# A change to a kernel

A Trainium2 kernel in Tile. Each change is traced through the code before it is run; then its result is given, and at the end why.

## The inputs

From the reference program:

~~~python
D_MODEL = 1024
BATCH = 1
SEQ = 512
DEPTH = 2
PLE_DIM = 256
GRID_W = 64
EPS = 1e-6
ROPE_THETA = 10000.0
HA = 4
DH_A = 64
DV_A = 2 * DH_A
WIDTH_A = HA * DV_A
QBLK = 128
CB = 512
CONV_W = 31
HC = 8
DC = 64
WIDTH_C = HC * DC
NA_KR = 8
NA_KC = 16
D_FF = int(math.ceil(8 * D_MODEL / 3 / 256) * 256)
COLS = [
    HA * 2 * DH_A,
    HA * 2 * DH_A,
    WIDTH_A,
    2 * CB,
    WIDTH_C,
    WIDTH_C,
    WIDTH_C,
    3 * D_MODEL,
]
SPLITS = list(np.cumsum(COLS)[:-1].tolist())
D_IN = int(sum(COLS))
kernel_name = "hybrid_diffattn_conformer_natten_block"
_drawn_inputs = setup_inputs
def setup_inputs(seed: int = 0) -> dict:
    key = jax.random.key(seed)
    ks = iter(jax.random.split(key, 32))
    L, D = DEPTH, D_MODEL
    def nrm(shape, scale):
        return jax.random.normal(next(ks), shape, jnp.float32) * scale
    def gain(shape):
        return 1.0 + nrm(shape, 0.02)
    return {
        "x": nrm((BATCH, SEQ, D), 1.0),
        "p": nrm((DEPTH, BATCH, SEQ, PLE_DIM), 1.0),
        "norm_mix": gain((L, D)),
        "w_in": nrm((L, D, D_IN), D ** -0.5),
        "lam_q1": nrm((L, DH_A), 0.1),
        "lam_k1": nrm((L, DH_A), 0.1),
        "lam_q2": nrm((L, DH_A), 0.1),
        "lam_k2": nrm((L, DH_A), 0.1),
        "subln_g": gain((L, DV_A)),
        "conv_w": nrm((L, CONV_W, 1, CB), CONV_W ** -0.5),
        "conv_b": nrm((L, CB), 0.02),
        "cln_g": gain((L, CB)),
        "cln_b": nrm((L, CB), 0.02),
        "rpb": nrm((L, HC, 2 * NA_KR - 1, 2 * NA_KC - 1), 0.02),
        "w_br_a": nrm((L, WIDTH_A, D), WIDTH_A ** -0.5),
        "w_br_b": nrm((L, CB, D), CB ** -0.5),
        "w_br_c": nrm((L, WIDTH_C, D), WIDTH_C ** -0.5),
        "w_o": nrm((L, D, D), D ** -0.5),
        "norm_ffn": gain((L, D)),
        "w_ffn_gate": nrm((L, D, D_FF), D ** -0.5),
        "w_ffn_up": nrm((L, D, D_FF), D ** -0.5),
        "w_ffn_down": nrm((L, D_FF, D), D_FF ** -0.5),
        "norm_ple": gain((L, D)),
        "w_ple_in": nrm((L, PLE_DIM, D), PLE_DIM ** -0.5),
        "w_ple_gate": nrm((L, D, D), D ** -0.5),
        "norm_final": gain((D,)),
    }
def setup_inputs(seed=0):
    import zlib
    import numpy as np
    out = dict(_drawn_inputs(seed))
    spreads = {}
    factors = {'norm_mix': 2.743,
     'subln_g': 5.781,
     'conv_b': 3.297,
     'cln_g': 5.805,
     'cln_b': 6.187,
     'rpb': 8.0,
     'norm_ffn': 3.454,
     'norm_ple': 8.0,
     'norm_final': 2.804}
    for name, (base, spread) in spreads.items():
        noise = np.random.default_rng([zlib.crc32(name.encode()), seed]).standard_normal(out[name].shape)
        drawn = base * np.exp(spread * noise) if base else spread * noise
        out[name] = __import__('jax').numpy.asarray(drawn.astype(out[name].dtype))
    for name, factor in factors.items():
        out[name] = (out[name] * factor).astype(out[name].dtype)
    return out
~~~

## The kernel

This version passes the check below. Parts that the changes do not touch are left out, as marked.

~~~python
import math
import numpy as np
import concourse.bass as bass
import concourse.bacc as bacc
import concourse.tile as tile
from concourse import mybir
from concourse.bass_utils import run_bass_kernel_spmd
from concourse.masks import make_identity
F32 = mybir.dt.float32
F32R = mybir.dt.float32r
I32 = mybir.dt.int32
AF = mybir.ActivationFunctionType
ALU = mybir.AluOpType
AX = mybir.AxisListType
PSUM = bass.MemoryType.PSUM
DRAM = bass.MemoryType.DRAM
P = 128
L = 2
S = 512
GW = 64
GR = 8
D = 1024
KD = 8
HA = 4
HC = 8
CB = 512
CON3W = 31
HALO = CON3W // 2
NA_KR = 8
NA_KC = 16
NW = 256
KEY0 = (0, 64, 192, 256)
PLE = 256
DFF = 2816
NFB = DFF // P
PARTS = (range(0, 8), range(8, 15), range(15, 22))
EPS = 1e-6
OFF_QA, OFF_KA, OFF_VA, OFF_GLU = 0, 512, 1024, 1536
OFF_QC, OFF_KC, OFF_VC, OFF_G = 2560, 3072, 3584, 4096
FILL = -1.0e30
PAR_L = 8 + 8 + 8 + 1 + 4 + 4 + 4 + 4 * CON3W
PAR = L * PAR_L + 8
WARM = 8
BG = dict(glu=2, natten=1, values=3, diff=1, gatec=3, branchc=3, seven=2, merge=2)
FIRST = (["v"] * 4 + ["pt"] * 2 + ["y", "b"], ["y"] * 5 + ["pt"] * 2 + ["b"])
EARLY = 6
QUARTERS = (2, 4, 6)
ORDER = (0, 2, 4, 6, 1, 3, 5, 7)
GAP = 144
BACC = dict(dynamic_dma_scratch_size=1024)
def lam_init(i):
    return 0.8 - 0.6 * math.exp(-0.3 * i)
class Net:
    def __init__(self, nc, tc, a):
        self.nc, self.tc, self.a = nc, tc, a
        self.uid = 0
        self.phase = "pre"
        self.act_set = None
        self.act_now = []
        self.act_prev = []
        self.live = []
        self.queue = []
# ... lines 63 to 65 left out
        self.chunks = 0
        self.col = self.rb = self.xin = None
    def run(self, gen):
        e = [self.now, gen, self.phase]
        self.live.append(e)
        self.step(e)
        return e
    def step(self, e):
        ph, self.phase = self.phase, e[2]
        try:
            e[0] = self.now + next(e[1])
            e[2] = self.phase
        except StopIteration:
            self.live.remove(e)
        self.phase = ph
    def tick(self):
        self.now += 1
        for e in list(self.live):
            while e in self.live and e[0] <= self.now:
                self.step(e)
        if self.queue and max(self.free, self.queue[0][0]) <= self.now:
            _, gen, ph, gap = self.queue.pop(0)
            self.free = self.now + gap
            old, self.phase = self.phase, ph
            self.run(gen)
            self.phase = old
    def later(self, gen, delay, gap):
        self.queue.append((self.now + delay, gen, self.phase, gap))
    def drain(self, e):
        while e in self.live:
            self.step(e)
    def chunk(self):
        self.chunks += 1
        if self.chunks % 4 == 0:
            self.tick()
    def ready(self, fn):
        if self.rb is not None:
            fn()
        else:
            self.wait.append((self.phase, fn))
    def nm(self, s):
        self.uid += 1
        return f"{self.phase}_{s}_{self.uid}"
    def sb(self, tag, shape, dt=F32, bufs=None):
        return self.pool.tile(shape, dt, name=self.nm(tag), tag=tag, bufs=bufs or self.bufs[tag])
    def parts_of(self, tag, shape, n, dt=F32):
        t = self.sb(tag, [P, n, *shape], dt)
        return [t[:, k] for k in range(n)]
    def ps(self, tag, shape=(P, 512), dt=F32):
        return self.psum.tile(list(shape), dt, name=self.nm(tag), tag=tag, bufs=self.pbufs[tag])
    def act(self, out, in_, func, table=None, **kw):
        i = self.nc.scalar.activation(out, in_, func, **kw)
        if table is not None:
            if table != self.act_set:
                self.act_prev, self.act_now, self.act_set = self.act_now, [], table
            for q in self.act_prev:
                self.tc.add_manual_dep(
                    i.ins, q,
                    mybir.DependencyInfo(mybir.DependencyClass.NoSync, mybir.DependencyReason.DATA),
                    reason="table",
                )
            self.act_now.append(i.ins.name)
        return i
    def tt(self, out, a, b, op):
        return self.nc.vector.tensor_tensor(out, a, b, op)
    def stt(self, out, a, s, b, op0, op1):
        return self.nc.vector.scalar_tensor_tensor(out, a, s, b, op0, op1)
    def split(self, hi, lo, src):
        self.act(hi, src, AF.Copy)
        return self.tt(lo, src, hi.bitcast(F32), ALU.subtract)
    def weights(self, ap, n):
        with self.tc.high_priority(offset=min(self.w_ahead, self.tc.cur_priority - self.p0)):
            raw = self.sb("wr", [P, 1024])
            hi = self.sb("wh", [P, 1024], F32R)
            lo = self.sb("wl", [P, 1024], F32R)
            self.nc.sync.dma_start(raw[:, :n], ap[:, :n])
            self.low = self.split(hi[:, :n], lo[:, :n], raw[:, :n])
        return hi, lo
    def mm3(self, out, wh, wl, ah, al, first, last, **kw):
        mm = self.nc.tensor.matmul
        mm(out, wh, ah, start=first, stop=False, **kw)
        mm(out, wh, al, start=False, stop=False, **kw)
        mm(out, wl, ah, start=False, stop=last, **kw)
    def gemm(self, out, ap, acts, first=True, last=True):
        n = len(acts)
        for o in range(0, n, 8):
            c = min(8, n - o)
            wh, wl = self.weights(ap[:, o * P:(o + c) * P], c * P)
            for k in range(c):
                s = slice(k * P, (k + 1) * P)
                h = self.halves(acts[o + k])
                self.mm3(out, wh[:, s], wl[:, s], h[0], h[1],
                         first and o + k == 0, last and o + k == n - 1)
                self.chunk()
    def pair(self, outs, aps, acts):
        n = len(acts)
        ws = [self.weights(ap, n * P) for ap in aps]
        for ks in (range(n - 1), (n - 1,)):
            for out, (wh, wl) in zip(outs, ws):
                for k in ks:
                    s = slice(k * P, (k + 1) * P)
                    self.mm3(out, wh[:, s], wl[:, s], *self.halves(acts[k]), k == 0, k == n - 1)
                    self.chunk()
    def norm(self, sq, n, waits, done, spread=True, eps=None):
        nc = self.nc
        yield waits[0]
        st = self.ps("tr", (P, 4, P))
        for c in range(4):
            nc.tensor.transpose(st[:, c, :], sq[:, c * P:(c + 1) * P], self.ident)
        with self.tc.high_priority(offset=min(200, self.tc.cur_priority - self.p0) if n == D and self.p0 is not None else 0):
            sm = self.sb("sm", [P, 4])
            nc.vector.tensor_reduce(out=sm, in_=st, op=ALU.add, axis=AX.X)
            ms = self.sb("sm", [P, 4])
            if eps is None:
                nc.vector.tensor_scalar(ms, sm, 1.0 / n, EPS, ALU.mult, ALU.add)
            else:
                self.stt(ms, sm, 1.0 / n, eps, ALU.mult, ALU.add)
            col = self.sb("rc", [P, 4])
            nc.gpsimd.tensor_tensor(col, ms, self.power, ALU.pow)
        yield waits[1]
        bc = self.ps("tr", (P, 4, P))
        for c in range(4):
            nc.tensor.transpose(bc[:, c, :], col[:, c:c + 1].to_broadcast([P, P]), self.ident)
        bc = bc.rearrange("p a b -> p (a b)")
        done(col, self.spread(bc) if spread else bc)
    def rows(self, col, rb):
        self.col, self.rb = col, rb
        wait, self.wait = self.wait, []
        for ph, fn in wait:
            old, self.phase = self.phase, ph
            fn()
            self.phase = old
        if self.xin:
            self.renorm = self.run(self.scaled(self.xin))
            self.xin = None
    def scaled(self, xs):
        for k, x in enumerate(xs):
            yield 1
            self.tt(x, x, self.rb, ALU.mult)
            self.nc.sync.dma_start(self.hx[k], x)
            self.hs.append(self.operand(x, self.par(self.i, "mix", k), "h"))
    def main_norm(self, sq, waits=(2, 2), x=None):
        self.col = self.rb = None
        self.xin, self.hs = x, []
        self.run(self.norm(sq, D, waits, self.rows))
    def spread(self, bc):
        r = self.sb("rb", [P, 512])
        self.act(r, bc, AF.Copy)
        return r
    def operand(self, x, g, h):
        if h == "b":
            h = self.sb(h, [P, 512], F32R), self.sb(h, [P, 512], F32R)
        elif isinstance(h, str):
            h = self.sb(h, [P, 2, 512], F32R)
        hi, lo = self.halves(h)
        self.act(hi, x, AF.Copy, scale=g)
        self.low_x = self.stt(lo, x, g, hi.bitcast(F32), ALU.mult, ALU.subtract)
        return h
    def halves(self, h):
        return h if isinstance(h, tuple) else (h[:, 0, :], h[:, 1, :])
    def norm_chunk(self, k, x, g, tag, st, n=512):
        if k == KD - 1:
            self.sumsq(k, x, st)
        if n < 512:
            tag = tuple(a[:, :n] for a in self.halves(self.sb(tag, [P, 2, 512], F32R)))
        h = self.operand(x[:, :n], g, tag)
        if k < KD - 1:
            self.sumsq(k, x, st)
        return h
    def sumsq(self, k, x, st):
        if k == 0:
            st.append(self.sb("ss", [P, 512]))
            self.act(st[0], x, AF.Square)
        else:
            q = self.sb("t", [P, 512])
            self.act(q, x, AF.Square)
            self.tt(st[0], st[0], q, ALU.add)
    def build(self):
        nc, tc, a = self.nc, self.tc, self.a
        self.bufs = dict(wr=3, wh=3, wl=3, h=8, qk=2, kh=2, v=4, pt=2, y=5, z=5, x=4, t=7, rp=4,
                         e=4, a=3, r=2, rb=1, ss=1, sm=8, rc=4, b=2, s=8)
        self.bg, self.w_ahead = BG, 400
        self.pbufs = dict(mm=3, sc=2, tr=2, av=1)
        with tc.tile_pool(name="sb", bufs=1) as self.pool, \
                tc.tile_pool(name="ps", bufs=1, space=PSUM) as self.psum, \
                tc.tile_pool(name="dr", bufs=1, space=DRAM) as dram:
            xs = dram.tile([KD, P, 512], F32, name="xs")
            self.hx = dram.tile([KD, P, 512], F32, name="hx")
            self.pis = dram.tile([KD, P, 512], F32, name="pis")
# ... lines 255 to 260 left out
    def opening(self):
        nc, a = self.nc, self.a
        self.p0 = None
        self.parts = self.sb("par", [P, PAR], bufs=1)
        self.small()
        xc = [t for _ in range(KD // 2) for t in self.parts_of("x", [512], 2)]
# ... lines 267 to 273 left out
        for _ in range(WARM):
            nc.tensor.matmul(warm, self.zero_r, self.zero_r[:, None, :].to_broadcast([P, 4, P]),
                             start=True, stop=True)
        his = [t[:, o:o + 512] for t in [self.sb("y", [P, 1024], F32R) for _ in range(4)]
               for o in (0, 512)]
# ... lines 279 to 281 left out
        h, st = [], []
        self.i, self.phase = 0, "glu"
        for k in range(KD):
            if k:
                nc.sync.dma_start(xc[k], a["xT"][k])
                nc.sync.dma_start(raws[k], a["w_0"][k])
            if k == 3:
                nc.sync.dma_start(self.parts, a["par"])
            hi, lo = his[k], los[k]
            if k == 0:
# ... lines 292 to 311 left out
    def opening_products(self, hi, lo, ah, al):
        mm = self.nc.tensor.matmul
        cols = [slice(m * P, m * P + P) for m in range(len(self.first))]
        for m, ps in enumerate(self.first):
            mm(ps, hi[:, cols[m]], ah, start=True, stop=False)
            if m == 0:
                mm(ps, lo[:, cols[m]], ah, start=False, stop=False)
        for m, ps in enumerate(self.first):
            mm(ps, hi[:, cols[m]], al, start=False, stop=False)
        for m, ps in enumerate(self.first[1:], 1):
            mm(ps, lo[:, cols[m]], ah, start=False, stop=False)
    def small(self):
        for tag in ("ident", "ones"):
            self.sb(tag, [P, P], bufs=1)
        for tag in ("onesr", "zeror"):
            self.sb(tag, [P, P], F32R, bufs=1)
        for tag, n in (("b", 2 * NW), ("s", 10), ("sm", 8), ("rc", 4)):
            self.sb(tag, [P, n])
        for tag, n in (("lam", 2 * L), ("nlam", L), ("subg", L), ("power", 4)):
            self.sb(tag, [P, n], bufs=1)
        self.sb("gap", [P, GAP], bufs=1)
    def par(self, i, name, k=0):
        off = {"mix": 0, "ffn": 8, "ple": 16, "sub": 24, "cb": 25, "lg": 29, "lb": 33, "cw": 37}
        c = L * PAR_L + k if name == "fin" else i * PAR_L + off[name] + k
        return self.parts[:, c:c + 1]
# ... lines 337 to 349 left out
    def lambdas(self):
# ... lines 351 to 362 left out
        for i in range(L):
            v = self.nlam[:, i:i + 1]
            nc.vector.tensor_scalar(v, v, lam_init(i), -1.0, ALU.add, ALU.mult)
            nc.vector.tensor_scalar(self.subg[:, i:i + 1], self.par(i, "sub"),
                                    1.0 - lam_init(i), None, ALU.mult)
    def layer(self, i, h, xsrc, xs):
        self.i, self.h = i, h
        zs, cs = [], []
        self.todo = self.taps(zs, cs)
        self.glu(zs)
        if i == 0:
            self.lambdas()
        yc, ya, yb = [], [], []
        sn, sd = {}, {}
        self.natten_in(0, sn, yc)
        self.drain(self.renorm)
        self.h = self.hs
        self.natten_v(sn)
        last = self.glu_last(zs)
        self.natten_in(1, sn, yc)
        next(last)
        self.natten_in(2, sn, yc)
        next(last)
        self.natten_in(3, sn, yc)
        acc, gb = [], []
        self.diff_in(0, sd, ya)
        self.diff_v(0, sd)
        self.diff_in(1, sd, ya)
        self.gate_c(acc, 0)
        self.diff_in(2, sd, ya)
        self.diff_v(1, sd)
        self.diff_in(3, sd, ya)
        four = []
        for m in range(1, KD):
            self.gate_c(acc, m)
            if m in (2, 4, 6):
                four.append(self.quarters(self.loaded_pair(m // 2 - 1), self.h, m // 2 - 1))
        for g in acc:
            self.act(g, g, AF.Sigmoid, table="sigmoid")
        self.branch_c(acc, yc)
        four.append(self.quarters(self.loaded_pair(3), self.h, 3))
        self.merge(ya, yb, acc, cs, four)
        pairs = self.inputs()
        for n in range(4):
            self.input_block(pairs, n)
        mg = self.merged(acc)
        ws = self.pair_weights(4)
        x, h = self.w_o(mg, xsrc)
        self.input_pair(ws, pairs, 4)
        h = self.ffn(h, x)
        return self.ple(h, x, xs, self.inputs())
    def proj(self, col0, tag="mm"):
        if self.first:
            return self.first.pop(0)
        ps = self.ps(tag)
        self.gemm(ps, self.a["w_in"][self.i, col0 // P], self.h)
        return ps
    def glu(self, zs):
        self.phase = "glu"
        if not self.first:
            self.first = [self.ps("mm") for _ in range(2)]
            self.pair(self.first, [self.a["w_in"][self.i, (OFF_GLU + o) // P] for o in (CB, 0)], self.h)
        nc = self.nc
        for j in range(3):
            sg, ta = self.sb("t", [P, 512]), self.sb("t", [P, 512])
            z = self.sb("z", [P, GW + 2 * HALO, GR])
            zs.append(z)
            pg = self.proj(OFF_GLU + CB + j * P, "sc" if self.i == 0 and j == 2 else "mm")
            def gate(pg=pg, sg=sg):
                self.tt(sg, pg, self.rb, ALU.mult)
                self.act(sg, sg, AF.Sigmoid, table="sigmoid")
            self.ready(gate)
            pa = self.proj(OFF_GLU + j * P)
            def value(j=j, pa=pa, sg=sg, ta=ta, z=z):
                self.tt(ta, pa, self.rb, ALU.mult)
                zc = self.gated(z, ta, sg)
                if j:
                    self.background(zc, self.bg["glu"])
            self.ready(value)
    def gated(self, z, a, g):
        nc = self.nc
        zc = self.tt(z[:, HALO:HALO + GW, :].rearrange("p a b -> p (a b)"), a, g, ALU.mult)
        nc.vector.memset(z[:, 0:HALO, 0:1], 0.0)
        nc.vector.memset(z[:, HALO + GW:, GR - 1:GR], 0.0)
        nc.vector.tensor_copy(z[:, 0:HALO, 1:GR], z[:, GW:GW + HALO, 0:GR - 1])
        nc.vector.tensor_copy(z[:, HALO + GW:, 0:GR - 1], z[:, HALO:2 * HALO, 1:GR])
        return zc
    def glu_last(self, zs):
        self.phase = "glu"
        sg = self.sb("t", [P, 512])
        z = self.sb("z", [P, GW + 2 * HALO, GR])
        self.act(sg, self.proj(OFF_GLU + CB + 3 * P), AF.Sigmoid, table="sigmoid")
        yield
        self.phase = "glu"
        self.gated(z, self.proj(OFF_GLU + 3 * P), sg)
        zs.append(z)
        yield
    def taps(self, zs, cs):
        for j, z in enumerate(zs):
            zf = z.rearrange("p a b -> p (a b)")
            c = self.sb("z", [P, 512])
            cs.append(c)
            for d in range(CON3W):
                w = self.par(self.i, "cw", j * CON3W + d)
                src = zf[:, d * GR:d * GR + 512]
                if d == 0:
                    yield self.nc.vector.tensor_scalar(c, src, w, self.par(self.i, "cb", j),
                                                       ALU.mult, ALU.add)
                else:
                    yield self.stt(c, src, w, c, ALU.mult, ALU.add)
    def background(self, after, n):
        ph, self.phase = self.phase, "conv"
        for _ in range(n):
            i = next(self.todo, None)
            if i is not None:
                self.tc.add_manual_dep(
                    i.ins, after.ins.name,
                    mybir.DependencyInfo(mybir.DependencyClass.NoSync, mybir.DependencyReason.DATA),
                    reason="background")
        self.phase = ph
    def conv(self, cs, ys):
        self.phase = "conv"
        nc, i = self.nc, self.i
        for _ in self.todo:
            pass
        sm = self.sb("ss", [P, 512])
        self.tt(sm, cs[0], cs[1], ALU.add)
        self.tt(sm, sm, cs[2], ALU.add)
        self.tt(sm, sm, cs[3], ALU.add)
        hi, lo = self.parts_of("z", [512], 2, F32R)
        self.split(hi, lo, sm)
        yield 2
        mu = self.ps("tr")
        nc.tensor.matmul(mu, self.ones_r, hi, start=True, stop=False)
        nc.tensor.matmul(mu, self.ones_r, lo, start=False, stop=True)
        st = []
        for j, c in enumerate(cs):
            self.stt(c, mu, -1.0 / CB, c, ALU.mult, ALU.add)
            self.sumsq(j, c, st)
        def done(col, rb):
            for j, c in enumerate(cs):
                self.tt(c, c, rb, ALU.mult)
                sg = self.sb("t", [P, 512])
                self.act(sg, c, AF.Sigmoid, table="sigmoid",
                         scale=self.par(i, "lg", j), bias=self.par(i, "lb", j))
                self.nc.vector.tensor_scalar(c, c, self.par(i, "lg", j), self.par(i, "lb", j),
                                             ALU.mult, ALU.add)
                y = self.sb("z", [P, 2, 512], F32R)
                self.tt(c, c, sg, ALU.mult)
                self.split(y[:, 0, :], y[:, 1, :], c)
                ys.append(y)
        yield from self.norm(st[0], CB, (3, 1), done)
    def values(self, ap, parts):
        mm = self.nc.tensor.matmul
        accs = [self.ps("mm", (P, 2, 256)) for _ in range(2)]
        for o in range(0, KD, 4):
            wh, wl = self.weights(ap[:, o * 256:(o + 4) * 256], 1024)
            both = [(k, t) for k in range(o, o + 4) for t in range(4)]
            if o == 0:
                both.sort(key=lambda kt: kt[1] // 2)
            for n, (k, t) in enumerate(both):
                s = slice((k - o) * 256, (k - o + 1) * 256)
                out = accs[t // 2][:, t % 2, :]
                ts = slice(t * P, (t + 1) * P)
                mm(out, self.h[k][:, 0, ts], wh[:, s], start=k == 0 and t % 2 == 0,
                   stop=False, skip_group_check=True)
                mm(out, self.h[k][:, 0, ts], wl[:, s], start=False, stop=False,
                   skip_group_check=True)
                mm(out, self.h[k][:, 1, ts], wh[:, s], start=False,
                   stop=k == KD - 1 and t % 2 == 1, skip_group_check=True)
                if n % 2:
                    self.chunk()
        vs = []
        for acc in accs:
            v = self.sb("v", [P, 2, 512], F32R)
            for t in range(2):
                for hi, lo, a in parts(v[:, t], acc[:, t]):
                    self.split(hi, lo, a)
            vs.append(v)
        return vs
    def natten_in(self, pr, st, ys):
        self.phase = "natten"
        st4 = self.sb("qk", [P, 4, 512], F32R)
        k2 = self.sb("x", [P, 2, 512], F32R)
        for s, off in enumerate((OFF_QC, OFF_KC)):
            ps = self.proj(off + pr * P)
            f = 1.0 if s else 0.125
            nat, low = self.sb("kh", [P, 512], F32R), self.sb("t", [P, 512], F32R)
            if pr == 0:
                t = low.bitcast(F32)
                self.stt(t, ps, f, self.rb, ALU.mult, ALU.mult)
                ps, f = t, 1.0
            self.act(nat, ps, AF.Copy, scale=f)
            self.background(self.stt(low, ps, f, nat.bitcast(F32), ALU.mult, ALU.subtract),
                            self.bg["natten"])
            self.stack(nat, low, st4[:, 2 * s:2 * s + 2], k2 if s else None)
        ys.append(self.sb("y", [P, 2, 512], F32R))
        for n in range(4):
            self.later(self.natten_unit(pr, n // 2, n % 2, st4, k2, st, ys[pr]), 6 if pr == 3 else 5 if pr else 10, 1)
    def stack(self, nat, low, one, two):
        for n, part in enumerate((nat, low)):
            for st, r in ((one, 64 * n), (two, 64 - 64 * n)):
                for u in range(2):
                    if st is not None:
                        self.nc.sync.dma_start(st[r:r + 64, u].bitcast(F32),
                                               part[64 * u:64 * u + 64].bitcast(F32))
    def natten_v(self, st):
        self.phase = "natten"
        mm = self.nc.tensor.matmul
        accs = [self.ps(t) for t in ("mm", "mm", "av", "sc")]
        for o in range(0, KD, 2):
            wh, wl = self.weights(self.a["w_vc"][self.i][:, o * 512:(o + 2) * 512], 1024)
            self.background(self.low, self.bg["values"])
            for k in (o, o + 1):
                s = slice((k - o) * 512, (k - o + 1) * 512)
# ... lines 578 to 657 left out
    def gate_c(self, acc, m):
        self.phase = "gatec"
        ps = self.proj(OFF_G + 2 * D + m * P)
        if m % 2 == 0:
            acc += self.parts_of("x", [512], 2)
        self.background(self.act(acc[m], ps, AF.Copy), self.bg["gatec"])
    def branch_c(self, acc, ys):
        self.phase = "branchc"
        for m in range(KD):
            ps = self.ps("mm")
            self.gemm(ps, self.a["w_br_c"][self.i, m], ys)
            self.background(self.tt(acc[m], acc[m], ps, ALU.mult), self.bg["branchc"])
    def merge(self, ya, yb, acc, cs, four):
        self.halfs, self.sevens = 0, 0
        self.sums = [t for _ in range(2) for t in self.parts_of("qk", [1024], 2)]
        gs = [], []
        pairs = [self.gate_pair(n // 4, n % 4 * 2, four,
                                (("mm", "mm", "mm"), ("sc", "sc", "av"))[n % 2], gs[n // 4], n == 0)
                 for n in range(8)]
        conv = None
        def go(*ns):
            for n in ns:
                if n < 8:
                    self.phase = "gate" + "ab"[n // 4]
                    next(pairs[n], None)
        go(0, 0, 0, 0)
        for n in range(8):
            go(n + 1, n, n + 1, n, n + 1)
            if n == 4:
                conv = self.run(self.conv(cs, yb))
            for m in ((), (0, 1), (2, 3), (4, 5), (6, 7), (), (), ())[n]:
                self.branch("a", ya, acc, gs[0], m)
            if n == 6:
                self.drain(conv)
            for m in ((), (), (), (), (), (), (0, 1), (2, 3, 4, 5, 6, 7))[n]:
                self.branch("b", yb, acc, gs[1], m)
    def branch(self, name, ys, acc, gs, m):
        self.phase = "merge" + name
        if m % 2 == 0:
            self.both = self.weights(self.a["w_br_" + name][self.i, m // 2], 1024)
        wh, wl = self.both
        pb = self.ps("tr")
        for k, y in enumerate(ys):
            c = slice((m % 2 * 4 + k) * P, (m % 2 * 4 + k + 1) * P)
            self.mm3(pb, wh[:, c], wl[:, c], *self.halves(y), k == 0, k == 3)
            self.chunk()
        self.tt(gs[m], gs[m], pb, ALU.mult)
        self.background(self.tt(acc[m], acc[m], gs[m], ALU.add), self.bg["merge"])
    def merged(self, acc):
        out = []
        for m in range(KD):
            mg = self.sb("y" if m < 5 else "v", [P, 2, 512], F32R)
            self.split(mg[:, 0, :], mg[:, 1, :], acc[m])
            out.append(mg)
        return out
    def scores(self, out, st4, k2, u, qs, ks):
        for n, st in enumerate((st4[:, 2 + u], k2[:, u])):
            self.nc.tensor.matmul(out, st4[:, u, qs], st[:, ks], start=n == 0, stop=n == 1)
    def diff_in(self, head, st, ys):
        self.phase = "diff"
        if head == 0:
            st["tabs"] = []
            for t in range(2):
                c = self.sb("r", [P, 512])
                self.nc.sync.dma_start(c, self.a["rope"][t])
                st["tabs"].append(c)
        st4 = self.sb("qk", [P, 4, 512], F32R)
        k2 = self.sb("x", [P, 2, 512], F32R)
        for s, off in enumerate((OFF_QA, OFF_KA)):
            ps = self.proj(off + head * P)
            raw, rot = self.sb("rp", [P, 512]), self.sb("rp", [P, 512])
            self.act(raw, ps, AF.Copy, scale=1.0 if s else 0.125)
            for b in range(4):
                o = b ^ 1
                self.nc.sync.dma_start(rot[32 * b:32 * b + 32], raw[32 * o:32 * o + 32])
            self.background(self.tt(raw, raw, st["tabs"][0], ALU.mult), self.bg["diff"])
            self.tt(rot, rot, st["tabs"][1], ALU.mult)
            self.tt(raw, raw, rot, ALU.add)
            nat, low = self.sb("kh", [P, 512], F32R), raw.bitcast(F32R)
            self.split(nat, low, raw)
            self.stack(nat, low, st4[:, 2 * s:2 * s + 2], k2 if s else None)
        box = dict(s0=self.sb("sm", [P, 4]))
        for qt in range(4):
            self.later(self.diff_unit(head, qt, st4, k2, st, box, ys), 6 if head else 7, 2)
    def diff_v(self, g, st):
        self.phase = "diff"
        st["v", g] = self.values(self.a["w_va"][self.i, g], lambda v, a: ((v[:, 0:256], v[:, 256:512], a),))
    def diff_unit(self, head, qt, st4, k2, st, box, ys):
# ... lines 746 to 776 left out
        eps = self.sb("sm", [P, 4])
        self.stt(eps, box["s0"], EPS, box["s0"], ALU.mult, ALU.mult)
        o = self.sb("t", [P, 512])
        sq = self.sb("ss", [P, 512])
        self.act(sq, av, AF.Square)
        self.act(o, av, AF.Copy, scale=self.subg[:, i:i + 1])
        def done(col, bc):
            self.tt(o, o, bc, ALU.mult)
            y = self.sb("y", [P, 2, 512], F32R)
            self.split(y[:, 0, :], y[:, 1, :], o)
            ys.append(y)
        yield from self.norm(sq, P, (1, 2), done, spread=False, eps=eps)
# ... lines 789 to 806 left out
    def w_o(self, mg, xsrc):
        self.phase = "wo"
        xs, h, st, self.four = [], [], [], []
        self.zs = [self.parts_of("z", [2, 256], 2, F32R) for _ in range(4)]
        for m in range(KD):
# ... lines 812 to 828 left out
            if m in QUARTERS:
                j = QUARTERS.index(m)
                self.four.append(self.quarters(self.scaled_pair(xs, j), h, j))
        self.four.append(self.quarters(self.scaled_pair(xs, 3), h, 3))
        self.main_norm(st[0])
        return xs, h
    def scaled_pair(self, x, j):
        f = []
        for k in (2 * j, 2 * j + 1):
            v = self.sb("t", [P, 512])
            self.act(v, x[k], AF.Copy, scale=self.par(self.i, "ffn", k))
            f.append(v)
        if j < 2:
# ... lines 842 to 844 left out
        else:
            d = [q for n in range(2) for q in self.zs[2 * j - 4 + n]]
        return f, d
    def loaded_pair(self, j):
        f = []
        for k in (2 * j, 2 * j + 1):
            v = self.sb("t", [P, 512])
            self.nc.sync.dma_start(v, self.hx[k])
            self.act(v, v, AF.Copy, scale=self.par(self.i, "mix", k))
            f.append(v)
        if j in (1, 3):
            d = [q for _ in range(2) for q in self.parts_of(("v", "pt")[j // 2], [2, 256], 2, F32R)]
        else:
            d = [self.sb(t, [P, 2, 256], F32R) for t in (("rp", "rp"), ("kh", "b"))[j // 2] for _ in range(2)]
        return f, d
    def quarters(self, fd, h, j):
        one, two = slice(0, 256), slice(256, 512)
        f, d = fd
        b11, b12, b21, b22 = f[0][:, one], f[0][:, two], f[1][:, one], f[1][:, two]
        u = self.sb("t", [P, 2, 256])
        w = self.sb("t", [P, 2, 256])
        t1, t2, t3, t4 = u[:, 0], u[:, 1], w[:, 0], w[:, 1]
        self.tt(t1, b11, b12, ALU.subtract)
        self.stt(t2, t1, -1.0, b22, ALU.mult, ALU.subtract)
        self.tt(t3, b22, b12, ALU.subtract)
        self.stt(t4, t2, -1.0, b21, ALU.mult, ALU.subtract)
        for o, t in zip(d, (t1, t2, t3, t4)):
            self.held = self.split(o[:, 0], o[:, 1], t)
        ha, hb = self.halves(h[2 * j]), self.halves(h[2 * j + 1])
        cut = lambda p, c: (p[0][:, c], p[1][:, c])
        return dict(b11=cut(ha, one), b21=cut(hb, one), b22=cut(hb, two),
                    **{f"t{n + 1}": (o[:, 0], o[:, 1]) for n, o in enumerate(d)})
    def sides(self, wg, wu, spare, hint):
        nc = self.nc
        with self.tc.high_priority(offset=min(self.w_ahead, self.tc.cur_priority - self.p0)):
            lo, up = slice(0, 512), slice(512, 1024)
            g, a22 = self.sb("wr", [P, 1024]), self.sb("r", [P, 512])
# ... lines 882 to 887 left out
            nc.sync.dma_start(a22, wu[:, up])
            for q in (s1, s2):
                nc.gpsimd.dma_start(q, wu[:, lo], accum_op=ALU.add)
            ws = {}
            def halve(hi, lo, src, names):
                i = self.split(hi, lo, src)
                for q, name in enumerate(names):
                    c = slice(q * 512, q * 512 + 512)
                    ws[name] = (hi[:, c], lo[:, c])
                return i
            wide = lambda: (self.sb("wh", [P, 1024], F32R), self.sb("wl", [P, 1024], F32R))
            i = halve(*wide(), g, ("a11", "a12"))
            if hint == 1:
                self.behind(i, self.held)
            low = halve(self.sb("a" if spare is None else "kh", [P, 512], F32R),
                        self.sb("a", [P, 512], F32R), a22, ("a22",))
            halve(*wide(), sums[0], ("s1", "s2"))
            i = self.tt(s3, s1, a22, ALU.add)
            self.behind(i, low)
            if hint is not None:
                self.behind(i, self.held if hint else self.mark)
            self.tt(s4, s3, g[:, up], ALU.add)
            if spare is None:
                for q, name in ((s3, "s3"), (s4, "s4")):
                    halve(*(self.sb("e", [P, 512], F32R) for _ in range(2)), q, (name,))
            else:
                halve(*spare, sums[1], ("s3", "s4"))
        return ws
    def product(self, ws, bs, out, w, b, first=False):
        wh, wl = ws[w]
        mm = self.nc.tensor.matmul
        for k in range(4):
            c = slice(k * P, k * P + P)
            bh, bl = bs[k][b]
            mm(out, wh[:, c], bh, start=first and k == 0, stop=False, skip_group_check=True)
            mm(out, wh[:, c], bl, start=False, stop=False, skip_group_check=True)
            mm(out, wl[:, c], bh, start=False, stop=k == 3, skip_group_check=True)
        self.chunk2()
    def gate_pair(self, g, m, bs, tags, gs, early):
        self.phase = "gate" + "ab"[g]
        bg = self.bg["seven"]
        wg, wu = (self.a["w_g"][self.i, g * KD + n] for n in (m, m + 1))
        ws = self.sides(wg, wu, None, None)
        C, A, Q = (self.ps(t, (P, 256)) for t in tags)
        def product(*args):
            self.product(ws, bs, *args)
        product(C, "a11", "b11", True)
        self.background(self.act(A, C, AF.Copy), bg)
        yield
        g0, g1 = self.sb("t", [P, 512]), self.sb("t", [P, 512])
        one, two = slice(0, 256), slice(256, 512)
        sig = lambda o, i, **kw: self.act(o, i, AF.Sigmoid, table="sigmoid", **kw)
        if early:
            Z = self.ps("tr", (P, 256))
            product(Z, "s4", "b22", True)
            self.act(g0[:, two], Z, AF.Copy)
            product(C, "a12", "b21")
            yield
        T = self.ps("tr", (P, 256))
        product(T, "s1", "t3", True)
        self.background(self.act(g1[:, one], T, AF.Copy), bg)
        yield
        product(A, "s3", "t2")
        self.background(self.act(Q, A, AF.Copy), bg)
        if not early:
            product(C, "a12", "b21")
        yield
        product(A, "s2", "t1")
        self.background(self.act(g1[:, two], A, AF.Copy), bg)
        sig(g0[:, one], C)
        product(Q, "a22", "t4")
        self.tt(g1[:, two], g1[:, two], g1[:, one], ALU.add)
        self.tt(g1[:, one], Q, g1[:, one], ALU.add)
        if early:
            self.tt(g0[:, two], A, g0[:, two], ALU.add)
        sig(g1, g1, scale=-1.0)
        yield
        if not early:
            product(A, "s4", "b22")
        sig(g0[:, two], g0[:, two] if early else A)
        gs += [g0, g1]
    def seven(self, wg, wu, bs, tags, spare, md, hint, early):
        ws = self.sides(wg, wu, spare, hint)
        C, A, Q = (self.ps(t, (P, 256)) for t in tags)
        def product(*args):
            self.product(ws, bs, *args)
        gg, uu = self.sb("t", [P, 2, 256]), self.sb("t", [P, 2, 256])
        def corner():
            product(C, "a12", "b21")
            if not early:
                self.tt(gg[:, 0], C, self.halved(0), ALU.mult)
        product(C, "a11", "b11", True)
        self.act(A, C, AF.Copy)
        yield
        if early:
            Z = self.ps("tr", (P, 256))
            product(Z, "s4", "b22", True)
            self.act(gg[:, 1], Z, AF.Copy)
            corner()
            yield
        T = self.ps("tr", (P, 256))
# ... lines 989 to 1008 left out
        def rest(then):
            i = self.act(gg, gg, AF.Silu, table="silu")
            if then is not None:
                self.behind(i, then)
            self.tt(gg, gg, uu, ALU.mult)
            self.held = self.split(*self.halves(md), gg.rearrange("p a b -> p (a b)"))
        self.pending.append(rest)
    def halved(self, n):
        return self.rb[:, n * 256:n * 256 + 256]
    def sevens_of(self, pairs, head):
        def go(*gens):
            for g in gens:
                next(g, None)
# ... lines 1022 to 1030 left out
    def behind(self, i, then):
        self.tc.add_manual_dep(
            i.ins, then.ins.name,
            mybir.DependencyInfo(mybir.DependencyClass.NoSync, mybir.DependencyReason.DATA),
            reason="order",
        )
    def flush(self, then=None):
        while self.pending:
            self.pending.pop(0)(then)
    def chunk2(self):
        self.halfs += 1
        if self.halfs % 2 == 0:
            self.tick()
    def ffn(self, h, x):
        self.phase = "ffn"
        i = self.i
        self.halfs, self.pending = 0, []
        st, hn, bs = [], [], self.four
        spare = [[self.sb(t, [P, 1024], F32R) for _ in range(2)] for t in ("pt", "y")]
# ... lines 1050 to 1079 left out
    def inputs(self):
        self.phase = "pin"
        pairs = []
        for k in range(2):
            r = self.sb("t", [P, 512])
            self.nc.sync.dma_start(r, self.a["pT"][self.i, k])
            hi, lo = self.sb("e", [P, 512], F32R), self.sb("e", [P, 512], F32R)
            self.split(hi, lo, r)
            pairs.append((hi, lo))
        return pairs
    def input_block(self, pairs, m):
        self.phase = "pin"
        ps = self.ps("sc")
        self.gemm(ps, self.a["w_pi"][self.i, m], pairs)
        o = self.sb("t", [P, 512])
        self.act(o, ps, AF.Copy)
        self.nc.sync.dma_start(self.pis[m], o)
    def pair_weights(self, m):
        self.phase = "pin"
        nc = self.nc
        raw = self.sb("t", [P, 2, 256])
        hi, lo = self.sb("kh", [P, 2, 256], F32R), self.sb("a", [P, 2, 256], F32R)
        with self.tc.high_priority(offset=min(self.w_ahead, self.tc.cur_priority - self.p0)):
            for b in range(2):
                nc.sync.dma_start(raw[:, b], self.a["w_pi"][self.i, m + b])
            self.split(hi, lo, raw)
        return hi, lo
    def input_pair(self, ws, pairs, m):
        self.phase = "pin"
# ... lines 1109 to 1119 left out
    def embedded(self, m):
        t = self.sb("a", [P, 512])
        self.nc.sync.dma_start(t, self.pis[m])
        return t
    def ple(self, h, x, xs, pairs):
        self.phase = "ple"
        nc, i = self.nc, self.i
        last = i == L - 1
        hn, st = [], []
# ... lines 1129 to 1141 left out
            def gate(pg=pg, g=g):
                self.tt(g, pg, self.rb, ALU.mult)
                self.act(g, g, AF.Sigmoid, table="sigmoid")
# ... lines 1145 to 1150 left out
            def rest(m=m, pi=pi, g=g):
                self.tt(g, g, pi, ALU.mult)
                self.tt(x[m], x[m], g, ALU.add)
                if last:
                    hn.append(self.sb("h", [P, 512]))
                    self.act(hn[m], x[m], AF.Copy, scale=self.par(0, "fin", m))
                    self.sumsq(m, x[m], st)
                else:
                    nc.sync.dma_start(xs[m], x[m])
                    hn.append(self.norm_chunk(m, x[m], self.par(i + 1, "mix", m), FIRST[1][m], st))
# ... lines 1161 to 1164 left out
        self.main_norm(st[0], (3, 2), x=x)
        return hn
    def gains(self):
        o = self.ps("tr", (P, 2, P))
        for u in range(2):
            g = self.par(0, "fin", KD - 2 + u)
            self.nc.tensor.transpose(o[:, u], g.to_broadcast([P, P]), self.ident)
        self.gain = self.sb("b", [P, 2 * P])
        self.act(self.gain, o.rearrange("p a b -> p (a b)"), AF.Copy)
    def final(self, h, x, pairs, hn, most):
        nc, i, mm = self.nc, self.i, self.nc.tensor.matmul
        def side_by_side(src, k0, n):
            raw = self.sb("wr", [P, n, 2, P])
            hi, lo = self.sb("wh", [P, n, 2 * P], F32R), self.sb("wl", [P, n, 2 * P], F32R)
            with self.tc.high_priority(offset=self.w_ahead):
                for b in range(2):
                    nc.sync.dma_start(raw[:, :, b], src[KD - 2 + b][:, k0 * P:(k0 + n) * P]
                                      .rearrange("p (a b) -> p a b", b=P))
                self.split(hi, lo, raw.rearrange("p a b c -> p a (b c)"))
            return [(hi[:, k], lo[:, k]) for k in range(n)]
# ... lines 1185 to 1188 left out
        def products(out, ws, acts, t, ks):
            ts = slice(t * P, (t + 1) * P)
            for k in ks:
                hi, lo = self.halves(acts[k])
                a, z = k == 0, k == len(acts) - 1
                mm(out, hi[:, ts], ws[k][0], start=a, stop=False)
                mm(out, hi[:, ts], ws[k][1], start=False, stop=False)
                mm(out, lo[:, ts], ws[k][0], start=False, stop=z)
        def turn(tag, src, t):
            o = self.ps(tag, (P, 4, P))
            for u, a in enumerate(src):
                nc.tensor.transpose(o[:, u], a[:, t * P:(t + 1) * P], self.ident)
            return o.rearrange("p a b -> p (a b)")
# ... lines 1202 to 1231 left out
        pair, low, pgs, vs, columns, summed = [], [], [], [], [], []
        places = ("av", "mm", "av", "sc")
        def inputs(t):
            pis.append(self.ps("sc", (P, 256)))
            products(pis[t], wi, pairs, t, range(2))
        def chunks(t):
            pair.append(turn("tr", (hn[4], hn[5], x[0], x[1]), t))
# ... lines 1239 to 1276 left out
def _ordered(w):
    b = _blocks(w).reshape(L, -1, P, KD, P)
    return np.ascontiguousarray(b[:, :, :, ORDER]).reshape(L, -1, P, D)
def _twos(w):
    b = _blocks(w).reshape(L, KD // 2, 2, P, CB).transpose(0, 1, 3, 2, 4)
    return np.ascontiguousarray(b).reshape(L, KD // 2, P, 2 * CB)
def _blocks(w):
    k, m = w.shape[-2:]
    lead = w.shape[:-2]
    n = len(lead)
    w = w.reshape(*lead, k // P, P, m // P, P)
    w = w.transpose(*range(n), n + 2, n + 1, n, n + 3)
    return np.ascontiguousarray(w).reshape(*lead, m // P, P, (k // P) * P)
def _vblocks(w):
    w = w.reshape(L, KD, P, 2, 256).transpose(0, 3, 2, 1, 4)
    return np.ascontiguousarray(w).reshape(L, 2, P, KD * 256)
def _wide(w):
    w = w.reshape(L, KD, P, 512).transpose(0, 2, 1, 3)
    return np.ascontiguousarray(w).reshape(L, P, KD * 512)
def _cols(v):
    v = v.reshape(-1, v.shape[-1])
    return v.reshape(v.shape[0], -1, P).transpose(2, 0, 1).reshape(P, -1)
def _token_order():
    t = np.arange(S)
    return (t % GR) * GW + t // GR
def _rope_tables():
    inv = np.float32(1.0) / (10000.0 ** (np.arange(0, 64, 2) / 64)).astype(np.float32)
    ang = np.arange(S, dtype=np.float32)[:, None] * inv[None, :]
    ang = np.concatenate([ang, ang], axis=-1)
    cos, sin = np.cos(ang), np.sin(ang)
    sin[:, :32] = -sin[:, :32]
    n = _token_order()
    return np.ascontiguousarray(
        np.stack([np.concatenate([c[n].T, c[n].T], axis=0) for c in (cos, sin)])).astype(np.float32)
# ... lines 1311 to 1325 left out
def _first(w):
    c = [OFF_GLU + (0 if m % 2 else CB) + m // 2 * P for m in range(4)]
    w = np.concatenate([w[:, o:o + P] for o in c], axis=1)
    return np.ascontiguousarray(w).reshape(KD, P, 4 * P)
# ... lines 1330 to 1333 left out
    par = []
# ... lines 1335 to 1348 left out
        "bias": _bias_tiles(f["rpb"]),
# ... lines 1350 to 1365 left out
def kernel(**inputs):
    arrays = _layout(inputs)
    nc = bacc.Bacc("TRN2", target_bir_lowering=False, num_devices=1, **BACC)
    a = {n: nc.dram_tensor(n, x.shape, mybir.dt.from_np(x.dtype), kind="ExternalInput").ap()
         for n, x in arrays.items()}
    a["out"] = nc.dram_tensor("out", (S, D), F32, kind="ExternalOutput").ap()
# ... lines 1372 to 1379 left out
~~~

## The check

Each version is built for the chip and then run in the instruction-level simulator with its race detector on. The run must end, and the outputs must be finite and agree with the reference within bounds. A version can fail by a data race, a semaphore race, a deadlock, NaN or inf, wrong values, a read of memory that it has not written, or a refusal by the build. The simulator fills memory that was never written with NaN and refuses most reads of bytes that still belong to an earlier tile. Tile gives a tile its slot at its first write; tiles of one tag take their slots in the order in which the code first writes them, while other ready work may be reordered; a deadlock over slots is found when the kernel is built. The race detector takes semaphore waits and drains, with what follows from them, as order. Queue order serves between TensorE's matmuls and transposes, except in the row-tile case below; on another engine it does not order a compute instruction's write after an earlier compute instruction's read, whatever the distance. It also counts as data races, when nothing orders them, two engines on one PSUM bank and 32-partition quadrant, reads included; two matmuls from different row tiles of one tiling mode into one bank and quadrant; and two Pool instructions in which different Q7 cores both read or both write the same 16 partitions, the cores being counted from each operand's start partition. A wait on an engine's compute instruction covers its earlier compute instructions. Most reads of SBUF or PSUM bytes last written under another tensor's name are refused, padding included.

## Change 1, to the kernel above

~~~diff
--- before.py
+++ after.py
@@ -25,6 +25,7 @@
 HC = 8
 CB = 512
 CON3W = 31
+FAR = 20
 HALO = CON3W // 2
 NA_KR = 8
 NA_KC = 16
@@ -41,7 +42,7 @@
 PAR_L = 8 + 8 + 8 + 1 + 4 + 4 + 4 + 4 * CON3W
 PAR = L * PAR_L + 8
 WARM = 8
-BG = dict(glu=2, natten=1, values=3, diff=1, gatec=3, branchc=3, seven=2, merge=2)
+BG = dict(glu=2, natten=1, values=3, diff=1, gatec=2, branchc=2, seven=1, merge=1)
 FIRST = (["v"] * 4 + ["pt"] * 2 + ["y", "b"], ["y"] * 5 + ["pt"] * 2 + ["b"])
 EARLY = 6
 QUARTERS = (2, 4, 6)
@@ -166,7 +167,7 @@
                     s = slice(k * P, (k + 1) * P)
                     self.mm3(out, wh[:, s], wl[:, s], *self.halves(acts[k]), k == 0, k == n - 1)
                     self.chunk()
-    def norm(self, sq, n, waits, done, spread=True, eps=None):
+    def norm(self, sq, n, waits, done, spread="rb", eps=None):
         nc = self.nc
         yield waits[0]
         st = self.ps("tr", (P, 4, P))
@@ -187,7 +188,7 @@
         for c in range(4):
             nc.tensor.transpose(bc[:, c, :], col[:, c:c + 1].to_broadcast([P, P]), self.ident)
         bc = bc.rearrange("p a b -> p (a b)")
-        done(col, self.spread(bc) if spread else bc)
+        done(col, self.spread(bc, spread) if spread else bc)
     def rows(self, col, rb):
         self.col, self.rb = col, rb
         wait, self.wait = self.wait, []
@@ -208,8 +209,8 @@
         self.col = self.rb = None
         self.xin, self.hs = x, []
         self.run(self.norm(sq, D, waits, self.rows))
-    def spread(self, bc):
-        r = self.sb("rb", [P, 512])
+    def spread(self, bc, tag):
+        r = self.sb(tag, [P, 512])
         self.act(r, bc, AF.Copy)
         return r
     def operand(self, x, g, h):
@@ -387,6 +388,7 @@
         acc, gb = [], []
         self.diff_in(0, sd, ya)
         self.diff_v(0, sd)
+        far = self.run(self.far_taps(zs[3]))
         self.diff_in(1, sd, ya)
         self.gate_c(acc, 0)
         self.diff_in(2, sd, ya)
@@ -395,10 +397,12 @@
         four = []
         for m in range(1, KD):
             self.gate_c(acc, m)
-            if m in (2, 4, 6):
+            if m in (2, 4):
                 four.append(self.quarters(self.loaded_pair(m // 2 - 1), self.h, m // 2 - 1))
+        self.drain(far)
         for g in acc:
             self.act(g, g, AF.Sigmoid, table="sigmoid")
+        four.append(self.quarters(self.loaded_pair(2), self.h, 2))
         self.branch_c(acc, yc)
         four.append(self.quarters(self.loaded_pair(3), self.h, 3))
         self.merge(ya, yb, acc, cs, four)
@@ -460,9 +464,9 @@
     def taps(self, zs, cs):
         for j, z in enumerate(zs):
             zf = z.rearrange("p a b -> p (a b)")
-            c = self.sb("z", [P, 512])
+            c = self.sb("z", [P, 512]) if j < 3 else self.far
             cs.append(c)
-            for d in range(CON3W):
+            for d in range(FAR if j == 3 else 0, CON3W):
                 w = self.par(self.i, "cw", j * CON3W + d)
                 src = zf[:, d * GR:d * GR + 512]
                 if d == 0:
@@ -470,6 +474,20 @@
                                                        ALU.mult, ALU.add)
                 else:
                     yield self.stt(c, src, w, c, ALU.mult, ALU.add)
+    def far_taps(self, z):
+        zf = z.rearrange("p a b -> p (a b)")
+        self.phase = "conv"
+        self.far = self.sb("rb", [P, 512])
+        for d in range(FAR):
+            w = self.par(self.i, "cw", 3 * CON3W + d)
+            src = zf[:, d * GR:d * GR + 512]
+            if d == 0:
+                self.act(self.far, src, AF.Identity, scale=w, bias=self.par(self.i, "cb", 3))
+            else:
+                p = self.sb("b", [P, 512])
+                self.act(p, src, AF.Copy, scale=w)
+                self.nc.gpsimd.dma_start(self.far, p, accum_op=ALU.add)
+            yield 1 + d % 2
     def background(self, after, n):
         ph, self.phase = self.phase, "conv"
         for _ in range(n):
@@ -511,7 +529,7 @@
                 self.tt(c, c, sg, ALU.mult)
                 self.split(y[:, 0, :], y[:, 1, :], c)
                 ys.append(y)
-        yield from self.norm(st[0], CB, (3, 1), done)
+        yield from self.norm(st[0], CB, (3, 1), done, "a")
     def values(self, ap, parts):
         mm = self.nc.tensor.matmul
         accs = [self.ps("mm", (P, 2, 256)) for _ in range(2)]
@@ -903,7 +921,8 @@
                         self.sb("a", [P, 512], F32R), a22, ("a22",))
             halve(*wide(), sums[0], ("s1", "s2"))
             i = self.tt(s3, s1, a22, ALU.add)
-            self.behind(i, low)
+            if spare is not None:
+                self.behind(i, low)
             if hint is not None:
                 self.behind(i, self.held if hint else self.mark)
             self.tt(s4, s3, g[:, up], ALU.add)
~~~

### Trace

1. The diff, hunk by hunk.
- `FAR = 20` is a new constant.
- `BG` lowers four counts of background taps: gatec 3→2, branchc 3→2, seven 2→1, merge 2→1.
- `norm` and `spread` now take a pool tag; the default "rb" replaces a hard-coded "rb".
- `layer` starts `far_taps(zs[3])` after `diff_v(0)` and drains it after the `gate_c` loop. The quarters call for j=2 moves from m=6 to after that drain.
- `taps` for j=3 takes `self.far` as accumulator and runs d=20..30.
- `far_taps` is new: one "rb" tile, nineteen "b" tiles, ACT writes, and accumulating DMAs on the Pool queue.
- `conv` asks `norm` for tag "a".
- `sides` drops one NoSync edge when `spare is None`.

2. Are all taps of channel block 3 counted once? In `far_taps`, d=0 writes far = z·w0 + bias. d=1, 10 and 19 each write p = z·w_d and add it by DMA. The source is `zf[:, d * GR:d * GR + 512]`, so d=19 reads 152..663, inside 94·8 = 752. `taps` then does d=20..30, the last reading 240..751. That is 20 + 11 = 31. The weight index `3 * CON3W + d` equals `j * CON3W + d` at j=3, and `par(self.i, "cb", 3)` is the same bias. At j=3 the range starts at 20, so `if d == 0` cannot reset the accumulator. The sum matches up to fp32 rounding order.

3. Does `self.far` exist before `taps` reaches j=3? The generator evaluates `c = ... else self.far` only after 93 taps of blocks 0..2. Background calls printed before `diff_v(0)` ends are 4 in glu, 8 in `natten_in`, 12 if `natten_v`'s four weight loads each call it, and 2 in `diff_in(0)`: about 26. The natten units are left out, so the count is not complete, but there is a wide margin to 93. `zs[3]` exists too, because the second `next(last)` appends it before `natten_in(3)`.

4. Could a j=3 tap run before `far_taps` has ended? If so, the stt and the DMA adds touch the same tile, and Tile tracks each as an access to it. Both are additions, so either trace order gives the same sum. `self.drain(far)` precedes merge, hence precedes `for _ in self.todo` in `conv`.

5. Are the accumulating DMAs ordered among themselves? The Trainium skill, on DMA, says that two DMAs through one queue are not ordered and that an accumulate beside another access to the same bytes loses writes unless the completion semaphore is waited for. Here `dma_start(self.far, p, accum_op=ALU.add)` names the same tile each time. Tile records the write-after-write dependency and emits a semaphore wait, and likewise orders the d=0 ACT write before d=1 and the last add before the DVE stt. Accumulation is legal from the Pool queue, and no cast occurs because both sides are F32. Its [128, 512] destination has the shape of the accumulate in `sides`, a row per partition, so the small `dynamic_dma_scratch_size` faces no larger transfer.

6. The "rb" tag has one slot: does anyone still read the old `self.rb` after far's first write? Printed readers are `gate` and `value` in `glu`, `natten_in` with pr == 0, and `scaled`. All are traced before `natten_v`, since `self.drain(self.renorm)` empties `scaled`. `halved` and `ple` read the row made by later norms. `natten_unit` and part of `natten_v` are left out, and nothing printed suggests a read there. The release of the old tile depends on all its accessors, so far's write waits for them.

7. Does any "rb" tile get written while far is live? Far's last reads are in `done` of `conv`, at `split(y..., c)` for j=3. The diff units call `norm` with `spread=False`. The conv norm, which formerly took "rb", would have needed the slot while far was still to be read by `self.tt(c, c, rb, ...)`, a cycle. The tag "a" avoids it. The next "rb" is in `main_norm` at the end of `w_o`, after `drain(conv)` at n=6. This closes on the changed `norm` call itself.

8. Does the extra "a" tile deadlock its three slots? Each `sides` with `spare is None` takes hi and lo, both released by product "a22" of that pair. At n=6, `go(7, 6, 7, 6, 7)` runs sides 7 first, then pair 6's fourth step containing "a22".
 - If the row comes before sides 7: hi6, lo6, row. hi7 waits for the row's four multiplies or for a22 of pair 6.
 - If it comes after: hi6, lo6, hi7 fill the slots; lo7 and the row take what a22 of pair 6 frees.

9. Does a22 of pair 6 need something held by conv? It uses Q ("sc" or "av" banks), t4 and its own weights. The conv row's source `bc` holds a "tr" bank while waiting, but pair 6 took its T in its second step, already past. No cycle forms. After conv, `pair_weights` and `embedded` take "a" normally.

10. The "b" tag has two slots, each at least [P, 512] F32 since `small` writes 2·NW = 512. The old h[7] pair in "b" is replaced by `self.h = self.hs`, with tag "h", well before. Natten units, left out, may hold bias tiles there. Each p lives from one ACT copy to one DMA, and that DMA needs only far and the preceding add, so a natten tile queued behind p is always served. A p queued behind natten tiles waits for natten work that reads nothing from far.

11. Why does the j=2 quarters call move? `loaded_pair(2)` takes both "b" slots, `("kh", "b")[j // 2]` with j=2, and holds them until the gate products. At m=6 any p tile still undrained would have been queued behind those. Now `drain(far)` comes first, so all nineteen p tiles precede it. The list `four` still fills as 0, 1, 2, 3.

12. The "z" tag, five slots: formerly four c tiles plus hi/lo. Now three c tiles, with z3 released once d=30 and the far reads finish. The hi/lo pair and y0 take the two free slots, y1 takes hi/lo, y2 takes c0's and y3 c1's. Each release is earlier in trace order, so this is looser than before.

13. Are the ACT operands legal? `AF.Identity` with [P,1] scale and bias and `AF.Copy` with a [P,1] scale read SBUF and write SBUF F32. The Trainium skill's ScalarE page says cheap functions such as identity and copy sit in every table set, so no wrong table is active. The bytes of `self.parts` come from the "par" DMA, and z's pads are filled by `gated`.

14. The removed edge `behind(i, low)` was NoSync only. s3 reads s1 and a22; low reads a22 and writes the "a" tile. Neither overwrites the other's input, so either order on DVE is correct, and the accesses remain tracked. Lower `BG` counts only shift taps to the loop at conv's start.

15. Forecast. No fault was found. The riskiest access is the chain of accumulating DMAs into a single-slot "rb" tile; Tile's dependency on the one named tile orders it, and `done, "a")` keeps the slot from being asked for twice. The remaining doubt lies with the left-out natten lines and the slot schedule. The version is expected to pass.

Verdict before the run: it passes the check (chance of passing: 83 in 100).

### Result

The version passed the check.

## Why change 1 passed

A near version deadlocked:

~~~text
DeadlockException: Deadlock detected!
Tile conv_b_659_3258 (needed by I-3259, InstActivation from kernel.py::118) is waiting for a slot of tag 'b' of pool 'sb' (bufs=2); all of that tag's slots are held by gatec_b_642_3184, gatec_b_643_3185.
Tile ffn_qk_1068_5566 (needed by I-5570, InstDMACopy from kernel.py::902) is waiting for a slot of tag 'qk' of pool 'sb' (bufs=2); all of that tag's slots are held by branchc_qk_725_3579, branchc_qk_726_3580.
Tile wo_x_976_5139 (needed by I-5140, InstDMACopy from kernel.py::832) is waiting for a slot of tag 'x' of pool 'sb' (bufs=4); all of that tag's slots are held by gatec_x_431_2131, gatec_x_563_2829, gatec_x_603_3009, gatec_x_637_3172.
[cut]
~~~

From that version to this one:

~~~diff
--- before.py
+++ after.py
@@ -398,10 +398,11 @@
         for m in range(1, KD):
             self.gate_c(acc, m)
-            if m in (2, 4, 6):
+            if m in (2, 4):
                 four.append(self.quarters(self.loaded_pair(m // 2 - 1), self.h, m // 2 - 1))
+        self.drain(far)
         for g in acc:
             self.act(g, g, AF.Sigmoid, table="sigmoid")
+        four.append(self.quarters(self.loaded_pair(2), self.h, 2))
         self.branch_c(acc, yc)
-        self.drain(far)
         four.append(self.quarters(self.loaded_pair(3), self.h, 3))
         self.merge(ya, yb, acc, cs, four)
@@ -487,5 +488,5 @@
                 self.act(p, src, AF.Copy, scale=w)
                 self.nc.gpsimd.dma_start(self.far, p, accum_op=ALU.add)
-            yield 2
+            yield 1 + d % 2
     def background(self, after, n):
         ph, self.phase = self.phase, "conv"
~~~

The change could most easily have broken on the two-slot tag `b`. `loaded_pair(2)` takes both slots through `(("rp", "rp"), ("kh", "b"))[j // 2]`, and these tiles are read by the gate products in `merge`, up to the last pairs. Each p tile of `far_taps` wants the same tag.

In the near version the j=2 quarters ran at m=6 and `self.drain(far)` stood only after `branch_c`. The message shows the result: `conv_b_659_3258`, needed by an `InstActivation`, waits while `gatec_b_642_3184` and `gatec_b_643_3185` hold both slots.

The rest of the cycle is read from the code and is likely: without that p, `self.far` is incomplete, so `conv` cannot form its sum and `mu` cannot be written. The later gate pairs' `T` tiles share tag `tr` and follow `mu` in first-write order, so the products that would free the `b` tile read as `t3` never run; the other, read as `t4`, is likely held too, since `manual_schedule` keeps TensorE's later products behind `mu` in the order written. The `qk` and `x` lines look like followers.

Here `self.drain(far)` comes first and `loaded_pair(2)` after it, so all nineteen p tiles precede the two long-lived ones. The deciding rule, slots given in the order of first writes, is the checker's statement about Tile; the message confirms the holders.

The trace in hindsight. Step 11 decided it: it names both `b` slots, their long hold until the gate products, and the drain placed first. It does not follow the return path through `mu` and `tr`.

Three false wordings. In step 10: "`small` writes 2·NW = 512". `small` only allocates there through `self.sb(tag, [P, n])`; the width 512 is right. In step 2, "d=1, 10 and 19 each write p" names three taps, but `far_taps` writes and adds a p for every d from 1 to 19. In step 9, Q of pair 6 is said to use "sc" or "av"; `[n % 2]` gives pair 6 the tags `("mm", "mm", "mm")`, so its Q is "mm", and the Q of an odd pair is "av", never "sc". Pair 6's Q is first written in its third step, before the step with "a22", so the conclusion of step 9 does not depend on this.

The other numbers recount: 20 + 11 = 31 taps, 94·8 = 752, 4 + 8 + 12 + 2 = 26 early taps, nineteen p tiles. Steps 3, 6 and 10 lean on left-out `natten_v` and `natten_unit` lines. The pass settles those doubts, and the slot schedule of steps 8 and 12, for the simulator; a run on the chip is not run.

To carry over. When short-lived tiles are added to a tag that a later step fills with long-lived ones, check that every short-lived first write is traced before the long-lived ones, and whether the long-lived tiles' last readers wait, through any shared tag, on the short-lived chain.
